# A change to a kernel

A Trainium2 kernel in Tile for eight cores. Each change is traced through the code before it is run; then its result is given, and at the end why.

## The inputs

From the reference program:

~~~python
D_MODEL = 1024
BATCH = 1
SEQ = 512
DEPTH = 1
ML_HEADS = 4
ML_HEAD_DIM = 128
ML_WIDTH = ML_HEADS * ML_HEAD_DIM
ML_CHUNK = 128
CONV_WIDTH = 4
ATT_Q_HEADS = 8
ATT_KV_HEADS = 2
ATT_HEAD_DIM = 64
ATT_WIDTH = ATT_Q_HEADS * ATT_HEAD_DIM
ATT_KV_WIDTH = ATT_KV_HEADS * ATT_HEAD_DIM
WINDOW = 128
ROPE_THETA = 10000.0
D_MIX = ML_WIDTH + ATT_WIDTH
COL_SIZES = (2 * ML_WIDTH, ML_WIDTH, ML_WIDTH, ML_HEADS, ML_HEADS, ATT_WIDTH, ATT_KV_WIDTH, ATT_KV_WIDTH)
SPLIT_POINTS = tuple(sum(COL_SIZES[:i + 1]) for i in range(len(COL_SIZES) - 1))
D_IN_PROJ = sum(COL_SIZES)
N_GROUPS = 4
EXPERTS_PER_GROUP = 8
N_EXPERTS = N_GROUPS * EXPERTS_PER_GROUP
TOP_K_INNER = 2
D_EXPERT = 256
LN_EPS = 1e-5
ALPHA = (2.0 * DEPTH) ** 0.25
BETA = (8.0 * DEPTH) ** -0.25
kernel_name = "hymba_mlstm_swa_hiermoe_deepnorm"
~~~

The reference program's inputs, by name, type and shape, before any split over the cores:

~~~text
x: bfloat16 [1, 512, 1024]
w_in: bfloat16 [1, 1024, 2824]
conv_w: bfloat16 [1, 4, 1024]
conv_b: bfloat16 [1, 1024]
mlstm_gate_bias: bfloat16 [1, 2, 4]
mlstm_norm_w: bfloat16 [1, 512]
attn_sinks: bfloat16 [1, 8]
w_out: bfloat16 [1, 1024, 1024]
ln1_w: bfloat16 [1, 1024]
ln1_b: bfloat16 [1, 1024]
w_group_router: bfloat16 [1, 1024, 4]
b_group_router: bfloat16 [1, 4]
w_expert_router: bfloat16 [1, 1024, 32]
b_expert_router: bfloat16 [1, 32]
w_exp_gate: bfloat16 [1, 32, 1024, 256]
w_exp_up: bfloat16 [1, 32, 1024, 256]
w_exp_down: bfloat16 [1, 32, 256, 1024]
ln2_w: bfloat16 [1, 1024]
ln2_b: bfloat16 [1, 1024]
~~~

## The kernel

This version passes the check below. Parts that the changes do not touch are left out, as marked.

~~~python
import math
import ml_dtypes
import numpy as np
import concourse.bass as bass
from concourse import mybir
AL = mybir.AluOpType
AF = mybir.ActivationFunctionType
BF = mybir.dt.bfloat16
F32 = mybir.dt.float32
ALPHA = 2.0 ** 0.25
EPS = 1e-5
CAP = 64
GROUPS = [list(range(8))]
def input_shard_spec():
    e = ("core_a", "core_b", "hbm")
    return {
        "w_exp_gate": (None, e, None, None),
        "w_exp_up": (None, e, None, None),
        "w_exp_down": (None, e, None, None),
    }
def _constants():
    ident = np.eye(128, dtype=np.float32)
    rot = np.zeros((128, 128), np.float32)
    for m in range(128):
        if m % 64 < 32:
            rot[m + 32, m] = -1.0
        else:
            rot[m - 32, m] = 1.0
    k, m = np.meshgrid(np.arange(128), np.arange(128), indexing="ij")
    strict = (k < m).astype(np.float32)
    fold = np.zeros((128, 4, 64), np.float32)
    for s in range(4):
        for p in range(16):
            fold[p::16, s, 16 * s + p] = 1.0
    cb = np.concatenate([ident, rot, strict, np.ones((128, 128), np.float32), fold.reshape(128, 256), np.repeat(np.eye(128, 4, dtype=np.float32), 64, 1)], 1)
    pair = 0.5 * (k % 64 == m % 64)
    iota = np.tile(np.arange(CAP, dtype=np.float32)[None] + 1, (128, 1))
    tie = np.tile(0.125 * np.arange(4, dtype=np.float32)[None], (128, 1))
    quad = 0.25 * (k % 32 == m % 32)
    cf = np.concatenate([ident, (k <= m).astype(np.float32), pair, iota, iota + CAP, tie, quad], 1).astype(np.float32)
    hd = np.arange(128) % 32
    inv = (10000.0 ** (-np.arange(32, dtype=np.float32) / np.float32(32))).astype(np.float32)[hd]
    pos = np.arange(640, dtype=np.float32) - 128
    ang = inv[:, None] * pos[None, :]
    cs = np.stack([np.cos(ang), np.sin(ang)], 1).astype(np.float32)
    i = np.arange(64)[:, None]
    j = np.arange(192)[None, :]
    band = (j <= i + 128) & (j > i)
    am = np.zeros((8, 128, 192), np.float32)
    for c in range(8):
        ok = band & (64 * c - 128 + j >= 0)
        am[c] = np.tile(np.where(ok, 0.0, -1e9), (2, 1))
# ... lines 53 to 62 left out
def kernel(tc, ins, outs):
# ... lines 64 to 66 left out
    cf_d = nc.inline_tensor(cf_, name="kcf")
# ... lines 68 to 70 left out
    ):
        n_names = [0]
        def T(shape, dt=BF, name=None, tag=None):
            n_names[0] += 1
            tag = tag or name or f"t{n_names[0]}"
            return sb.tile(shape, dt, name=f"{tag}_{n_names[0]}", tag=tag)
        def PS(shape=(128, 512), dt=F32, name=None):
            n_names[0] += 1
            return pp.tile(list(shape), dt, name=name or f"p{n_names[0]}", tag="bank")
        V, S, G, P = nc.vector, nc.scalar, nc.gpsimd, nc.tensor
        fill = T([128, 512], BF, "fill")
        V.memset(fill[:], 0.0)
        cb = T([128, 1024], BF, "cb")
        cf = T([128, 644], F32, "cf")
        x_sb = T([128, 4, 1024], BF, "x_sb")
        D = nc.sync
        D.dma_start(out=x_sb[:, 0], in_=ins["x"][0, 0:128, :])
        S.dma_start(out=cb[:], in_=cb_d[:, :])
        for c in range(1, 4):
            D.dma_start(out=x_sb[:, c], in_=ins["x"][0, 128 * c : 128 * c + 128, :])
        D.dma_start(out=cf[:], in_=cf_d[:, :])
        pid = nc.partition_id()
        hh = pid // 2
        jj = pid % 2
        ident, rotm, strict, ones_b = (cb[:, 128 * q : 128 * q + 128] for q in range(4))
        fold = cb[:, 512:768].rearrange("p (s m) -> p s m", s=4)
        identf, utri, pairm = (cf[:, 128 * q : 128 * q + 128] for q in range(3))
        tie, quadm = cf[:, 512:516], cf[:, 516:644]
        W = ins["w_in"][0].rearrange("(k p) n -> p k n", p=128)
        wgt = T([128, 8, 8], BF, "wgt")
        wA = T([128, 8, 768], BF, "wA")
# ... lines 102 to 105 left out
        D.dma_start(out=wgt[:], in_=W[:, :, 2048:2056])
        gball = T([1, 2, 4], BF, "gball")
        G.dma_start(out=gball[:], in_=ins["mlstm_gate_bias"][:, :, :])
        rows = T([9, 128], BF, "rows")
        D.dma_start(out=rows[0:4, :], in_=ins["conv_w"][0, :, bass.ds(hh * 128, 128)])
        D.dma_start(out=rows[4:8, :], in_=ins["conv_w"][0, :, bass.ds(hh * 128 + 512, 128)])
        D.dma_start(out=rows[8:9, :], in_=ins["mlstm_norm_w"][:, bass.ds(hh * 128, 128)])
        cbias = T([1, 2, 128], BF, "cbias")
        D.dma_start(out=cbias[:], in_=ins["conv_b"].rearrange("o (a n) -> o a n", a=2)[:, :, bass.ds(hh * 128, 128)])
        D.dma_start(out=wv[:, :, 0:128], in_=W[:, :, bass.ds(hh * 128 + 1024, 128)])
        D.dma_start(out=wk[:], in_=W[:, :, bass.ds(hh * 128 + 512, 128)])
        per = T([128, 640], BF, "per")
        D.dma_start(out=per[:], in_=per_d[bass.ds(pid, 1), :, :].squeeze(0))
        cs = per[:, 0:384].rearrange("p (a t) -> p a t", a=2)
        amask, cmask = per[:, 384:576], per[:, 576:640]
        D.dma_start(out=wA[:], in_=W[:, :, 2056:2824])
        D.dma_start(out=wq[:], in_=W[:, :, bass.ds(hh * 128, 128)])
        D.dma_start(out=wo[:], in_=W[:, :, bass.ds(hh * 128 + 1536, 128)])
        wout = T([128, 8, 1024], BF, "wout")
        WO = ins["w_out"][0]
        D.dma_start(out=wout[0:64, 4:8, :], in_=WO[512:768, :].rearrange("(q p) n -> p q n", p=64))
        D.dma_start(out=wout[64:128, 4:8, :], in_=WO[768:1024, :].rearrange("(q p) n -> p q n", p=64))
        D.dma_start(out=wout[:, 0:4, :], in_=WO[0:512, :].rearrange("(q p) n -> p q n", p=128))
# ... lines 129 to 136 left out
        lnrow = T([4, 1024], BF, "lnrow")
# ... lines 138 to 141 left out
        wd = T([128, 4, 2, 1024], BF, "wd")
        eld = []
# ... lines 144 to 151 left out
        ones_r = T([1, 512], BF, "ones_r")
# ... lines 153 to 155 left out
        onesf = T([128, 128], F32, "onesf")
        V.memset(onesf[:], 1.0)
        zrow = T([1, 512], F32, "zrow")
        V.memset(zrow[:], 0.0)
        mhalf = T([128, 2], F32, "mhalf")
        V.memset(mhalf[:], -0.5)
        ukp = T([128, 516], BF, "ukp")
        V.memset(ukp[:, 0:4], 0.0)
        snd = T([128, 8, 64], BF, "snd")
        V.memset(snd[:], 0.0)
        epsr = T([1, 3], F32, "epsr")
        V.memset(epsr[:], 0.0)
        V.memset(epsr[:, 1:2], EPS / ALPHA**2)
        S.preload_act_table_set("natural_log_exp_and_others")
        def warm(n, cols=512):
            if n == 0:
                return
            pf = PS()
            for _ in range(n):
                P.matmul(pf[:, 0:cols], lhsT=fill[:, 0:128], rhs=fill[:, 0:cols], start=True, stop=True, skip_group_check=True)
# ... lines 176 to 215 left out
        S.activation(ga[:], gf, AF.Abs)
        S.activation(ga[:], ga[:], AF.Exp, scale=-1.0)
        S.activation(ga[:], ga[:], AF.Ln, bias=1.0)
        gt = T([1, 4], F32, "gt")
        S.activation(gt[:], ga[0:1, :], AF.Tanh)
        lf = T([128, 4], F32, "lf")
        V.scalar_tensor_tensor(lf[:], gf, 0.0, ga[:], AL.min, AL.subtract)
        pr = PS((128, 16), BF)
        P.transpose(pr[:, 0:9], rows[:, :], ident[0:9, 0:9])
        ccol = T([128, 9], F32, "ccol")
        V.tensor_copy(ccol[:], pr[:, 0:9])
        nwh = T([128, 1], F32, "nwh")
        V.tensor_scalar_mul(nwh[:], ccol[:, 8:9], 0.5 / ALPHA)
        diag = T([128, 8, 128], BF, "diag")
        for q in (4, 5, 6, 7, 0, 1, 2, 3):
            G.tensor_scalar_mul(diag[:, q], ident, ccol[:, q : q + 1])
        wr = T([128, 8, 36], BF, "wr")
        brow = T([1, 36], BF, "brow")
        G.dma_start(out=wr[:, :, 0:4], in_=ins["w_group_router"][0].rearrange("(k p) n -> p k n", p=128))
        G.dma_start(out=wr[:, :, 4:36], in_=ins["w_expert_router"][0].rearrange("(k p) n -> p k n", p=128))
        G.dma_start(out=brow[:, 0:4], in_=ins["b_group_router"][:, :])
        G.dma_start(out=brow[:, 4:36], in_=ins["b_expert_router"][:, :])
        pk = PS()
        for k in range(8):
            P.matmul(pk[:], lhsT=wk[:, k, :], rhs=xT[:, k, 128:640], start=(k == 0), stop=(k == 7))
        S.copy(ukp[:, 4:516], pk[:])
        pb = PS((128, 4))
        P.matmul(pb[:], lhsT=utri, rhs=lf[:], start=True, stop=False, skip_group_check=True)
        for c in range(3):
            P.matmul(
                pb[:, c + 1 : 4],
                lhsT=onesf[:],
                rhs=lf[:, c : c + 1].to_broadcast([128, 3 - c]),
                start=False,
                stop=(c == 2),
                skip_group_check=True,
            )
        bsb = T([128, 4], F32, "bsb")
        g4 = T([128, 4], F32, "g4")
        gbias = T([128, 4], F32, "gbias")
        V.tensor_tensor(g4[:], gi, pb[:], AL.subtract)
        V.tensor_copy(bsb[:], pb[:])
        LC = math.log(0.25 * 128.0 ** -0.5)
        V.tensor_scalar_add(gbias[:], g4[:], LC)
        pgr = PS((1, 512))
        pbr = PS((1, 512))
# ... lines 262 to 266 left out
        V.tensor_tensor_scan(mrow[:], pgr[:], zrow[:], 0.0, AL.max, AL.max)
        nmq = T([1, 4, 64], BF, "nmq")
        nmb = T([1, 4, 64], F32, "nmb")
        mrow4 = mrow[:].rearrange("o (i t) -> o i t", t=128)
        pbr4 = pbr[:].rearrange("o (i t) -> o i t", t=128)
        V.tensor_scalar_mul(nmq[:], mrow4[:, :, bass.ds(jj * 64, 64)], -1.0)
        V.tensor_tensor(nmb[:], nmq[:], pbr4[:, :, bass.ds(jj * 64, 64)], AL.subtract)
        lnp = T([128, 2, 512], BF, "lnp")
        lnq = T([128, 2, 256], BF, "lnq")
        for q in range(4):
            pl_ = PS()
            w_ = 64 if q < 2 else 32
            for n in range(128 // w_):
                P.matmul(
                    pl_[w_ * n : w_ * n + w_, 0 : 8 * w_],
                    lhsT=cb[0:4, 768 + 64 * q : 768 + 64 * q + w_],
                    rhs=lnrow[:, 8 * w_ * n : 8 * w_ * n + 8 * w_],
                    start=True,
                    stop=True,
                    skip_group_check=True,
                    tile_position=(0, w_ * n),
                )
            S.copy(lnp[:, q] if q < 2 else lnq[:, q - 2], pl_[:, 0 : 8 * w_])
        pkc = PS()
        for t in range(4):
            P.matmul(pkc[:], lhsT=diag[:, 4 + t], rhs=ukp[:, 1 + t : 513 + t], start=(t == 0), stop=False)
        P.matmul(pkc[:], lhsT=cbias[0:1, 1], rhs=ones_r[:], start=False, stop=True)
        kT = T([128, 512], BF, "kT")
        tk = T([128, 512], F32, "tk")
        S.activation(tk[:], pkc[:], AF.Tanh, scale=0.5)
        V.scalar_tensor_tensor(kT[:], tk[:], 1.0, pkc[:], AL.add, AL.mult)
        segs = [(0, 0, 256), (0, 256, 192), (1, 0, 128), (1, 128, 64)]
        pE = [PS(), PS()]
        esb = T([128, 2, 448], F32, "esb")
        for c, (bk, o, n) in enumerate(segs):
            P.matmul(pE[bk][:, o : o + n], lhsT=ones_r[:, 0:128], rhs=nmq[:, c:4, :], start=True, stop=False, skip_group_check=True)
            P.matmul(pE[bk][:, o : o + 64], lhsT=ident, rhs=cmask, start=False, stop=True, skip_group_check=True)
        for c, (bk, o, n) in enumerate(segs):
            S.activation(esb[:, bk, o : o + n], pE[bk][:, o : o + n], AF.Exp, bias=gbias[:, c : c + 1])
        pm = PS((128, 2))
        for ip in range(2):
            P.matmul(pm[:, ip : ip + 1], lhsT=nmb[:, 2 * ip : 2 * ip + 2, :], rhs=onesf[0:1, 0:1], start=True, stop=True)
        em = T([128, 2], F32, "em")
        S.activation(em[:], pm[:], AF.Exp)
        pqk = PS((128, 448))
        for p in range(4):
            for k in range(8):
# ... lines 314 to 344 left out
        r2 = T([128, 448], BF, "r2")
        qkr = T([128, 448], BF, "qkr")
        def rope_mul(out, src, tab):
            t3 = cs[:, tab, 128:192].unsqueeze(1).to_broadcast([128, 4, 64])
            V.tensor_tensor(out[:, 0:256].rearrange("p (q t) -> p q t", t=64), src[:, 0:256].rearrange("p (q t) -> p q t", t=64), t3, AL.mult)
            V.tensor_tensor(out[:, 256:448], src[:, 256:448], cs[:, tab, :], AL.mult)
        rope_mul(r1, qk, 0)
        rope_mul(r2, prot, 1)
        V.tensor_tensor(qkr[:], r1[:], r2[:], AL.add)
        pqc = PS((128, 4, 64))
        for t in range(4):
            P.matmul(pqc[:], lhsT=diag[:, t], rhs=uq[:, :, 1 + t : 65 + t], start=(t == 0), stop=False)
        P.matmul(pqc[:], lhsT=cbias[0:1, 0], rhs=ones_r[:, 0:256], start=False, stop=True)
        qT = T([128, 4, 64], BF, "qT")
        tq = T([128, 4, 64], F32, "tq")
        S.activation(tq[:], pqc[:], AF.Tanh, scale=0.5)
        V.scalar_tensor_tensor(qT[:], tq[:], 1.0, pqc[:], AL.add, AL.mult)
        pa = [PS((128, 2, 192)), PS((128, 2, 192))]
        for p in range(4):
            for u in range(2):
                r = slice(64 * u, 64 * u + 64)
                P.matmul(pa[p // 2][r, p % 2], lhsT=qkr[r, 64 * p : 64 * p + 64], rhs=qkr[r, 256:448], start=True, stop=False, skip_group_check=True, tile_position=(64 * u, 64 * u))
            P.matmul(pa[p // 2][:, p % 2], lhsT=ident, rhs=amask, start=False, stop=True, skip_group_check=True)
        pS = [PS(), PS()]
        wsb = T([128, 2, 448], BF, "wsb")
        for c, (bk, o, n) in enumerate(segs):
            P.matmul(pS[bk][:, o : o + n], lhsT=kT[:, 128 * c : 128 * c + 128], rhs=qT[:, c:4, :], start=True, stop=True, skip_group_check=True)
        V.tensor_tensor(wsb[:, 0, 0:448], esb[:, 0, 0:448], pS[0][:, 0:448], AL.mult)
        V.tensor_tensor(wsb[:, 1, 0:192], esb[:, 1, 0:192], pS[1][:, 0:192], AL.mult)
        pog = PS((128, 2, 128))
        for ip in range(2):
            for k in range(8):
                for u in range(2):
# ... lines 378 to 404 left out
        for ip in range(2):
# ... lines 406 to 416 left out
        for ip in range(2):
# ... lines 418 to 433 left out
        for p in range(4):
            S.activation(pr_sb[:, p], pa[p // 2][:, p % 2], AF.Exp, bias=nmx[:, p : p + 1], scale=0.125, accum_out=ssum[:, p : p + 1])
        V.scalar_tensor_tensor(ssum[:], ssum[:], ALPHA, esk[:], AL.mult, AL.add)
        rs = T([128, 4], F32, "rs")
        V.reciprocal(rs[:], ssum[:])
        prn = T([128, 4, 192], BF, "prn")
        for p in range(4):
            V.tensor_scalar_mul(prn[:, p], pr_sb[:, p], rs[:, p : p + 1])
        warm(4)
        pt1 = PS((128, 4, 128), BF)
        pt2 = PS((64, 4, 128), BF)
        for p in range(4):
            P.transpose(pt1[:, p], prn[:, p, 0:128], ident)
            P.transpose(pt2[:, p], prn[:, p, 128:192], ident)
        ptA = T([128, 4, 128], BF, "ptA")
        ptB = T([64, 4, 128], BF, "ptB")
        V.tensor_copy(ptA[:], pt1[:])
        S.copy(ptB[:], pt2[:])
        pht = PS((128, 4, 64), BF)
        for ip in range(2):
# ... lines 454 to 457 left out
        with tc.collective(replica_groups=GROUPS, shared_outs=[rcv[:]], sems=1) as cc:
            (sem,) = cc.sems
            inc = cc.remote_dma_broadcast_einops(rcv[:], snd[:], remote_sem=sem, rearrange="R p S f -> S p R f")
            cc.wait_inc(sem, inc, acquire=[rcv[:]])
        po = PS((128, 4, 64))
        for u in range(2):
# ... lines 464 to 469 left out
        py = PS()
        def oproj(k, f, first, last):
            for n in range(2):
                P.matmul(
                    py[64 * n : 64 * n + 64, :],
                    lhsT=f,
                    rhs=wout[:, k, 512 * n : 512 * n + 512],
                    start=first,
                    stop=last,
                    skip_group_check=True,
                    tile_position=(0, 64 * n),
                )
# ... lines 482 to 511 left out
        x1 = T([128, 512], BF, "x1")
        layer_norm(py[:], pairm, lnp[:, 0], lnp[:, 1], x1[:], (3, 5))
        xg = T([128, 4, 1024], BF, "xg")
        with tc.collective(replica_groups=GROUPS, shared_outs=[xg[:]], sems=1) as cc:
            (sem,) = cc.sems
            inc = 0
            for n in range(2):
# ... lines 519 to 524 left out
                )
            cc.wait_inc(sem, inc, acquire=[xg[:]])
        px = PS((128, 4, 128), BF)
        for t in range(4):
# ... lines 529 to 536 left out
        L = T([64, 36], F32, "L")
# ... lines 538 to 557 left out
        V.tensor_scalar_mul(nv1[:], top[:, 0:1], -1.0)
        ee = T([64, 32], F32, "ee")
        S.activation(ee[:], Em[:], AF.Exp, bias=nv1[:])
        es = T([64, 1], F32, "es")
        V.scalar_tensor_tensor(ee[:], Em[:], top[:, 1:2], ee[:], AL.is_ge, AL.mult, accum_out=es[:])
        V.tensor_tensor(es[:], es[:], gs[:], AL.mult)
        V.reciprocal(es[:], es[:])
        comb = T([64, 32], BF, "comb")
        comb_op = V.tensor_scalar_mul(comb[:], ee[:], es[:])
        cg = T([128, 4, 32], BF, "cg")
        with tc.collective(replica_groups=GROUPS, shared_outs=[cg[:]], sems=1) as cc:
            (sem,) = cc.sems
            inc = cc.remote_dma_broadcast_einops(cg[:], comb[:], remote_sem=sem, repeat="R (s p) f -> S (R p) s f", sizes={"s": 4})
            cc.wait_inc(sem, inc, acquire=[cg[:]])
        sync = mybir.DependencyInfo(mybir.DependencyClass.Sync, mybir.DependencyReason.DATA)
        for q, (a_, b_) in enumerate(zip(eld, eld[3:])):
            tc.add_manual_dep(b_.ins, a_.ins.name, sync, reason="three loads in flight")
        tc.add_manual_dep(eld[2].ins, snd_op.ins.name, sync, reason="behind the mixer exchange")
        tc.add_manual_dep(eld[8].ins, comb_op.ins.name, sync, reason="behind the router's exchange")
        warm(6)
        wc = T([128, 4, 4], BF, "wc")
        V.tensor_copy(wc[:], cg[:, :, bass.ds(pid * 4, 4)])
        msk = T([128, 4, 4], BF, "msk")
        V.tensor_single_scalar(msk[:], wc[:], 0.0, AL.is_gt)
        prk = PS((128, 4, 4))
        P.matmul(prk[:], lhsT=strict, rhs=msk[:], start=True, stop=False, skip_group_check=True)
        for s in range(3):
            P.matmul(
                prk[:, s + 1 : 4],
                lhsT=ones_b,
                rhs=msk[:, s : s + 1, :].to_broadcast([128, 3 - s, 4]),
                start=False,
                stop=(s == 2),
                skip_group_check=True,
            )
        val = T([128, 4, 4], F32, "val")
        valb = T([128, 4, 4], BF, "valb")
        V.scalar_tensor_tensor(valb[:], prk[:], 1.0, msk[:], AL.add, AL.mult)
        V.scalar_tensor_tensor(val[:], prk[:], 1.0, msk[:], AL.add, AL.mult)
        pcn = PS((128, 16))
        P.matmul(pcn[:], lhsT=ones_b, rhs=msk[:], start=True, stop=True)
        def gather(sel, xe):
            for d2 in range(4):
                pg = PS((128, 2, 256))
                for q in range(2):
                    d = 2 * d2 + q
                    for s in range(4):
                        P.matmul(pg[:, q], lhsT=xg[:, s, 128 * d : 128 * d + 128], rhs=sel[:, s], start=(s == 0), stop=(s == 3), skip_group_check=True)
                if d2 % 2 == 0:
                    V.tensor_copy(xe[:, 2 * d2 : 2 * d2 + 2], pg[:])
                else:
                    S.copy(xe[:, 2 * d2 : 2 * d2 + 2], pg[:])
        def slot_select():
            sel = T([128, 4, 4, CAP], BF, "sel", tag="mrow")
            for s in range(4):
                V.tensor_tensor(
                    sel[:, s],
                    iob[:, 0:1].to_broadcast([128, 4, CAP]),
                    valb[:, s].unsqueeze(2).to_broadcast([128, 4, CAP]),
                    AL.is_equal,
                )
            return sel
        def slot_transpose(sel):
            selT = T([128, 2, 512], BF, "selT", tag="zrow")
            for st in range(2):
# ... lines 623 to 637 left out
        def gate_up(blocks, tag):
# ... lines 639 to 657 left out
            return hT
        def expert_pair(xe, st):
            es_ = (2 * st, 2 * st + 1)
            return gate_up([(wg[:, e], wu[:, e], xe[:, :, 64 * e : 64 * e + 64]) for e in es_], str(st))
        def down_pair(hT, wsl, osb, st):
            for n in range(2):
                pd = PS()
# ... lines 665 to 677 left out
                else:
                    S.activation(osb[:, st, 512:1024], pd[:], AF.Copy, scale=wsl[:, st : st + 1])
        def scatter(selT, osb, n, s, last=True):
            pyy = PS()
            for st in range(2):
                P.matmul(
                    pyy[:],
                    lhsT=selT[:, st, 128 * s : 128 * s + 128],
                    rhs=osb[:, st, 512 * n : 512 * n + 512],
                    start=(st == 0),
                    stop=(last and st == 1),
                    skip_group_check=True,
                )
            return pyy
        sel = slot_select()
        warm(4)
        xe = T([128, 8, 256], BF, "xe")
        gather(sel, xe)
        cnt = T([128, 4], F32, "cnt")
        V.reduce_sum(cnt[:], pcn[:].rearrange("p (s e) -> p e s", e=4), mybir.AxisListType.X)
        cnt2 = T([128, 4], F32, "cnt2")
        V.tensor_tensor(cnt2[:], cnt[:], tie, AL.add)
        cmx = T([128, 1], F32, "cmx")
        V.reduce_max(cmx[:], cnt2[:], mybir.AxisListType.X)
        oh = T([128, 4], F32, "oh")
        V.tensor_single_scalar(oh[:], cnt2[:], cmx[:], AL.is_ge)
        ohi = T([1, 4], F32, "ohi")
        V.scalar_tensor_tensor(ohi[:], tie[0:1, :], 8.0, oh[0:1, :], AL.mult, AL.mult)
        eidx = T([1, 1], mybir.dt.int32, "eidx")
        with nc.allow_low_precision("small exact integer"):
            V.reduce_sum(eidx[:], ohi[:], mybir.AxisListType.X)
        ev = nc.values_load(eidx[0:1, 0:1], engines=[mybir.EngineType.SP], min_val=0, max_val=3)
        wg5 = T([128, 8, 256], BF, "wg5", tag="xT")
        wu5 = T([128, 8, 256], BF, "wu5", tag="xq")
        wd5 = T([128, 2, 1024], BF, "wd5")
        for t_, nm in ((wg5, "w_exp_gate"), (wu5, "w_exp_up"), (wd5, "w_exp_down")):
            D.dma_start(out=t_[:], in_=ins[nm][0, bass.ds(ev, 1)].rearrange("e (k p) n -> p (e k) n", p=128))
        ohb = oh[:].unsqueeze(1).to_broadcast([128, 4, 4])
        vo = T([128, 4, 4], F32, "vo")
# ... lines 717 to 721 left out
        for u in range(2):
            V.tensor_tensor(
                sel5[:, :, u],
                iob[:, 1:2].to_broadcast([128, 4, CAP]),
                val5[:].unsqueeze(2).to_broadcast([128, 4, CAP]),
                AL.is_equal,
            )
        wo5 = T([128, 4, 4], BF, "wo5")
        wc5 = T([128, 4], BF, "wc5")
        V.tensor_tensor(wo5[:], wc[:], ohb, AL.mult)
        with nc.allow_low_precision("one nonzero term"):
            V.reduce_sum(wc5[:], wo5[:], mybir.AxisListType.X)
        xe5 = T([128, 8, CAP], BF, "xe5")
        pg5 = PS((128, 8, CAP))
        for d in range(8):
            for s in range(4):
                P.matmul(pg5[:, d], lhsT=xg[:, s, 128 * d : 128 * d + 128], rhs=sel5[:, s, 0], start=(s == 0), stop=(s == 3), skip_group_check=True)
        S.copy(xe5[:], pg5[:])
        hT0 = expert_pair(xe, 0)
        selT, wsl = slot_transpose(sel)
        hT1 = expert_pair(xe, 1)
        selT5 = T([128, 512], BF, "selT5")
        pst5 = PS((128, 512), BF)
# ... lines 745 to 770 left out
        ys = T([128, 4, 1024], BF, "ys", tag="x_sb")
        yr = T([128, 4, 1024], BF, "yr", tag="wA")
        for s in range(4):
            pyy = [scatter(selT, osb, n, s, last=False) for n in range(2)]
            for n in range(2):
                r = slice(64 * n, 64 * n + 64)
                P.matmul(pyy[n][:], lhsT=selT5[r, 128 * s : 128 * s + 128], rhs=osb5[r, :], start=False, stop=True, skip_group_check=True, tile_position=(64 * n, 0))
            V.tensor_copy(ys[:, s, 0:512], pyy[0][:])
            S.copy(ys[:, s, 512:1024], pyy[1][:])
        V.scalar_tensor_tensor(cnt[:], oh[:], -float(CAP), cnt[:], AL.mult, AL.add)
        V.reduce_max(cmx[:], cnt[:], mybir.AxisListType.X)
        stp = T([1, 8], F32, "stp")
        V.tensor_scalar(stp[:], cf[0:1, 384:392], -1.0, float(CAP), AL.add, AL.mult)
        V.tensor_single_scalar(stp[:], stp[:], cmx[0:1, :], AL.is_lt)
        nblk = T([1, 1], mybir.dt.int32, "nblk")
        with nc.allow_low_precision("small exact integer"):
            V.reduce_sum(nblk[:], stp[:], mybir.AxisListType.X)
        V.scalar_tensor_tensor(val[:], ohb, -float(CAP), val[:], AL.mult, AL.add)
        nr = nc.values_load(nblk[0:1, 0:1], min_val=0, max_val=8)
        with tc.If(nr > 1):
            with tc.For_i(1, nr):
                V.tensor_scalar_add(val[:], val[:], -float(CAP))
                V.tensor_copy(valb[:], val[:])
                sel = slot_select()
                gather(sel, xe)
                selT, wsl = slot_transpose(sel)
                for st in range(2):
                    hT = expert_pair(xe, st)
                    down_pair(hT, wsl, osb, st)
                for n in range(2):
                    for s in range(4):
                        pyy = scatter(selT, osb, n, s)
                        V.tensor_tensor(ys[:, s, 512 * n : 512 * n + 512], ys[:, s, 512 * n : 512 * n + 512], pyy[:], AL.add)
        pz = []
        for h in range(2):
            z = PS((128, 256))
            for q in range(4):
                P.matmul(
                    z[32 * q : 32 * q + 32, :],
                    lhsT=ident[:, 64 * (q // 2) + 32 * h : 64 * (q // 2) + 32 * h + 32],
                    rhs=x1[:, 256 * (q % 2) : 256 * (q % 2) + 256],
                    start=True,
                    stop=False,
                    skip_group_check=True,
                    tile_position=(0, 32 * q),
                )
            pz.append(z)
        with tc.collective(replica_groups=GROUPS, shared_outs=[yr[:]], sems=2) as cc:
            incs = []
            for h in range(2):
                hs = slice(2 * h, 2 * h + 2)
                incs.append(
                    cc.remote_dma_broadcast_einops(
                        yr[:, hs], ys[:, hs], remote_sem=cc.sems[h], rearrange="R (S p) s f -> S (R p) s f", sizes={"S": 8}
                    )
                )
            for h in range(2):
                cc.wait_inc(cc.sems[h], incs[h], acquire=[yr[:, 2 * h : 2 * h + 2]])
        fa = T([64, 8, 1024], BF, "fa", tag="wout")
        with tc.collective(replica_groups=GROUPS, shared_outs=[fa[:]], sems=2) as cc:
            incs = []
            for h in range(2):
                for s in (2 * h, 2 * h + 1):
# ... lines 834 to 854 left out
            for h in range(2):
                cc.wait_inc(cc.sems[h], incs[h], acquire=[fa[32 * h : 32 * h + 32]])
        for h in range(2):
            r = slice(32 * h, 32 * h + 32)
            D.dma_start(out=outs[0][0].rearrange("(r p) f -> p r f", r=8)[r], in_=fa[r])
~~~

## The check

Each version is built for the chip and then run in the instruction-level simulator with its race detector on. The run must end, and the outputs must be finite and agree with the reference within bounds. A version can fail by a data race, a semaphore race, a deadlock, NaN or inf, wrong values, a read of memory that it has not written, or a refusal by the build. The simulator fills memory that was never written with NaN and refuses most reads of bytes that still belong to an earlier tile. Tile gives a tile its slot at its first write; tiles of one tag take their slots in the order in which the code first writes them, while other ready work may be reordered; a deadlock over slots is found when the kernel is built.

## Change 1, to the kernel above

~~~diff
--- before.py
+++ after.py
@@ -35,7 +35,7 @@
     cb = np.concatenate([ident, rot, strict, np.ones((128, 128), np.float32), fold.reshape(128, 256), np.repeat(np.eye(128, 4, dtype=np.float32), 64, 1)], 1)
     pair = 0.5 * (k % 64 == m % 64)
     iota = np.tile(np.arange(CAP, dtype=np.float32)[None] + 1, (128, 1))
-    tie = np.tile(0.125 * np.arange(4, dtype=np.float32)[None], (128, 1))
+    tie = np.tile(0.125 * (np.arange(32, dtype=np.float32) % 4)[None], (128, 1))
     quad = 0.25 * (k % 32 == m % 32)
     cf = np.concatenate([ident, (k <= m).astype(np.float32), pair, iota, iota + CAP, tie, quad], 1).astype(np.float32)
     hd = np.arange(128) % 32
@@ -81,21 +81,20 @@
         fill = T([128, 512], BF, "fill")
         V.memset(fill[:], 0.0)
         cb = T([128, 1024], BF, "cb")
-        cf = T([128, 644], F32, "cf")
+        cf = T([128, 672], F32, "cf")
         x_sb = T([128, 4, 1024], BF, "x_sb")
         D = nc.sync
         D.dma_start(out=x_sb[:, 0], in_=ins["x"][0, 0:128, :])
         S.dma_start(out=cb[:], in_=cb_d[:, :])
         for c in range(1, 4):
             D.dma_start(out=x_sb[:, c], in_=ins["x"][0, 128 * c : 128 * c + 128, :])
-        D.dma_start(out=cf[:], in_=cf_d[:, :])
         pid = nc.partition_id()
         hh = pid // 2
         jj = pid % 2
         ident, rotm, strict, ones_b = (cb[:, 128 * q : 128 * q + 128] for q in range(4))
         fold = cb[:, 512:768].rearrange("p (s m) -> p s m", s=4)
         identf, utri, pairm = (cf[:, 128 * q : 128 * q + 128] for q in range(3))
-        tie, quadm = cf[:, 512:516], cf[:, 516:644]
+        tie, quadm = cf[:, 512:544], cf[:, 544:672]
         W = ins["w_in"][0].rearrange("(k p) n -> p k n", p=128)
         wgt = T([128, 8, 8], BF, "wgt")
         wA = T([128, 8, 768], BF, "wA")
@@ -113,6 +112,7 @@
         cbias = T([1, 2, 128], BF, "cbias")
         D.dma_start(out=cbias[:], in_=ins["conv_b"].rearrange("o (a n) -> o a n", a=2)[:, :, bass.ds(hh * 128, 128)])
         D.dma_start(out=wv[:, :, 0:128], in_=W[:, :, bass.ds(hh * 128 + 1024, 128)])
+        D.dma_start(out=cf[:], in_=cf_d[:, :])
         D.dma_start(out=wk[:], in_=W[:, :, bass.ds(hh * 128 + 512, 128)])
         per = T([128, 640], BF, "per")
         D.dma_start(out=per[:], in_=per_d[bass.ds(pid, 1), :, :].squeeze(0))
@@ -163,6 +163,8 @@
         V.memset(ukp[:, 0:4], 0.0)
         snd = T([128, 8, 64], BF, "snd")
         V.memset(snd[:], 0.0)
+        zero4 = T([128, 4], F32, "zero4")
+        V.memset(zero4[:], 0.0)
         epsr = T([1, 3], F32, "epsr")
         V.memset(epsr[:], 0.0)
         V.memset(epsr[:, 1:2], EPS / ALPHA**2)
@@ -220,6 +222,8 @@
         S.activation(gt[:], ga[0:1, :], AF.Tanh)
         lf = T([128, 4], F32, "lf")
         V.scalar_tensor_tensor(lf[:], gf, 0.0, ga[:], AL.min, AL.subtract)
+        lfs = T([128, 4], F32, "lfs")
+        V.tensor_tensor_scan(lfs[:], lf[:], zero4[:], 0.0, AL.add, AL.add)
         pr = PS((128, 16), BF)
         P.transpose(pr[:, 0:9], rows[:, :], ident[0:9, 0:9])
         ccol = T([128, 9], F32, "ccol")
@@ -241,15 +245,7 @@
         S.copy(ukp[:, 4:516], pk[:])
         pb = PS((128, 4))
         P.matmul(pb[:], lhsT=utri, rhs=lf[:], start=True, stop=False, skip_group_check=True)
-        for c in range(3):
-            P.matmul(
-                pb[:, c + 1 : 4],
-                lhsT=onesf[:],
-                rhs=lf[:, c : c + 1].to_broadcast([128, 3 - c]),
-                start=False,
-                stop=(c == 2),
-                skip_group_check=True,
-            )
+        P.matmul(pb[:, 1:4], lhsT=onesf[:], rhs=lfs[:, 0:3], start=False, stop=True, skip_group_check=True)
         bsb = T([128, 4], F32, "bsb")
         g4 = T([128, 4], F32, "g4")
         gbias = T([128, 4], F32, "gbias")
@@ -271,43 +267,6 @@
         pbr4 = pbr[:].rearrange("o (i t) -> o i t", t=128)
         V.tensor_scalar_mul(nmq[:], mrow4[:, :, bass.ds(jj * 64, 64)], -1.0)
         V.tensor_tensor(nmb[:], nmq[:], pbr4[:, :, bass.ds(jj * 64, 64)], AL.subtract)
-        lnp = T([128, 2, 512], BF, "lnp")
-        lnq = T([128, 2, 256], BF, "lnq")
-        for q in range(4):
-            pl_ = PS()
-            w_ = 64 if q < 2 else 32
-            for n in range(128 // w_):
-                P.matmul(
-                    pl_[w_ * n : w_ * n + w_, 0 : 8 * w_],
-                    lhsT=cb[0:4, 768 + 64 * q : 768 + 64 * q + w_],
-                    rhs=lnrow[:, 8 * w_ * n : 8 * w_ * n + 8 * w_],
-                    start=True,
-                    stop=True,
-                    skip_group_check=True,
-                    tile_position=(0, w_ * n),
-                )
-            S.copy(lnp[:, q] if q < 2 else lnq[:, q - 2], pl_[:, 0 : 8 * w_])
-        pkc = PS()
-        for t in range(4):
-            P.matmul(pkc[:], lhsT=diag[:, 4 + t], rhs=ukp[:, 1 + t : 513 + t], start=(t == 0), stop=False)
-        P.matmul(pkc[:], lhsT=cbias[0:1, 1], rhs=ones_r[:], start=False, stop=True)
-        kT = T([128, 512], BF, "kT")
-        tk = T([128, 512], F32, "tk")
-        S.activation(tk[:], pkc[:], AF.Tanh, scale=0.5)
-        V.scalar_tensor_tensor(kT[:], tk[:], 1.0, pkc[:], AL.add, AL.mult)
-        segs = [(0, 0, 256), (0, 256, 192), (1, 0, 128), (1, 128, 64)]
-        pE = [PS(), PS()]
-        esb = T([128, 2, 448], F32, "esb")
-        for c, (bk, o, n) in enumerate(segs):
-            P.matmul(pE[bk][:, o : o + n], lhsT=ones_r[:, 0:128], rhs=nmq[:, c:4, :], start=True, stop=False, skip_group_check=True)
-            P.matmul(pE[bk][:, o : o + 64], lhsT=ident, rhs=cmask, start=False, stop=True, skip_group_check=True)
-        for c, (bk, o, n) in enumerate(segs):
-            S.activation(esb[:, bk, o : o + n], pE[bk][:, o : o + n], AF.Exp, bias=gbias[:, c : c + 1])
-        pm = PS((128, 2))
-        for ip in range(2):
-            P.matmul(pm[:, ip : ip + 1], lhsT=nmb[:, 2 * ip : 2 * ip + 2, :], rhs=onesf[0:1, 0:1], start=True, stop=True)
-        em = T([128, 2], F32, "em")
-        S.activation(em[:], pm[:], AF.Exp)
         pqk = PS((128, 448))
         for p in range(4):
             for k in range(8):
@@ -351,6 +310,36 @@
         rope_mul(r1, qk, 0)
         rope_mul(r2, prot, 1)
         V.tensor_tensor(qkr[:], r1[:], r2[:], AL.add)
+        pkc = PS()
+        for t in range(4):
+            P.matmul(pkc[:], lhsT=diag[:, 4 + t], rhs=ukp[:, 1 + t : 513 + t], start=(t == 0), stop=False)
+        P.matmul(pkc[:], lhsT=cbias[0:1, 1], rhs=ones_r[:], start=False, stop=True)
+        kT = T([128, 512], BF, "kT")
+        tk = T([128, 512], F32, "tk")
+        S.activation(tk[:], pkc[:], AF.Tanh, scale=0.5)
+        V.scalar_tensor_tensor(kT[:], tk[:], 1.0, pkc[:], AL.add, AL.mult)
+        lnp = T([128, 2, 512], BF, "lnp")
+        lnq = T([128, 2, 256], BF, "lnq")
+        for q in range(4):
+            pl_ = PS()
+            w_ = 64 if q < 2 else 32
+            for n in range(128 // w_):
+                P.matmul(
+                    pl_[w_ * n : w_ * n + w_, 0 : 8 * w_],
+                    lhsT=cb[0:4, 768 + 64 * q : 768 + 64 * q + w_],
+                    rhs=lnrow[:, 8 * w_ * n : 8 * w_ * n + 8 * w_],
+                    start=True,
+                    stop=True,
+                    skip_group_check=True,
+                    tile_position=(0, w_ * n),
+                )
+            S.copy(lnp[:, q] if q < 2 else lnq[:, q - 2], pl_[:, 0 : 8 * w_])
+        pa = [PS((128, 2, 192)), PS((128, 2, 192))]
+        for p in range(4):
+            for u in range(2):
+                r = slice(64 * u, 64 * u + 64)
+                P.matmul(pa[p // 2][r, p % 2], lhsT=qkr[r, 64 * p : 64 * p + 64], rhs=qkr[r, 256:448], start=True, stop=False, skip_group_check=True, tile_position=(64 * u, 64 * u))
+            P.matmul(pa[p // 2][:, p % 2], lhsT=ident, rhs=amask, start=False, stop=True, skip_group_check=True)
         pqc = PS((128, 4, 64))
         for t in range(4):
             P.matmul(pqc[:], lhsT=diag[:, t], rhs=uq[:, :, 1 + t : 65 + t], start=(t == 0), stop=False)
@@ -359,12 +348,19 @@
         tq = T([128, 4, 64], F32, "tq")
         S.activation(tq[:], pqc[:], AF.Tanh, scale=0.5)
         V.scalar_tensor_tensor(qT[:], tq[:], 1.0, pqc[:], AL.add, AL.mult)
-        pa = [PS((128, 2, 192)), PS((128, 2, 192))]
-        for p in range(4):
-            for u in range(2):
-                r = slice(64 * u, 64 * u + 64)
-                P.matmul(pa[p // 2][r, p % 2], lhsT=qkr[r, 64 * p : 64 * p + 64], rhs=qkr[r, 256:448], start=True, stop=False, skip_group_check=True, tile_position=(64 * u, 64 * u))
-            P.matmul(pa[p // 2][:, p % 2], lhsT=ident, rhs=amask, start=False, stop=True, skip_group_check=True)
+        segs = [(0, 0, 256), (0, 256, 192), (1, 0, 128), (1, 128, 64)]
+        pE = [PS(), PS()]
+        esb = T([128, 2, 448], F32, "esb")
+        for c, (bk, o, n) in enumerate(segs):
+            P.matmul(pE[bk][:, o : o + n], lhsT=ones_r[:, 0:128], rhs=nmq[:, c:4, :], start=True, stop=False, skip_group_check=True)
+            P.matmul(pE[bk][:, o : o + 64], lhsT=ident, rhs=cmask, start=False, stop=True, skip_group_check=True)
+        for c, (bk, o, n) in enumerate(segs):
+            S.activation(esb[:, bk, o : o + n], pE[bk][:, o : o + n], AF.Exp, bias=gbias[:, c : c + 1])
+        pm = PS((128, 2))
+        for ip in range(2):
+            P.matmul(pm[:, ip : ip + 1], lhsT=nmb[:, 2 * ip : 2 * ip + 2, :], rhs=onesf[0:1, 0:1], start=True, stop=True)
+        em = T([128, 2], F32, "em")
+        S.activation(em[:], pm[:], AF.Exp)
         pS = [PS(), PS()]
         wsb = T([128, 2, 448], BF, "wsb")
         for c, (bk, o, n) in enumerate(segs):
@@ -439,7 +435,7 @@
         prn = T([128, 4, 192], BF, "prn")
         for p in range(4):
             V.tensor_scalar_mul(prn[:, p], pr_sb[:, p], rs[:, p : p + 1])
-        warm(4)
+        warm(8)
         pt1 = PS((128, 4, 128), BF)
         pt2 = PS((64, 4, 128), BF)
         for p in range(4):
@@ -563,22 +559,22 @@
         V.tensor_tensor(es[:], es[:], gs[:], AL.mult)
         V.reciprocal(es[:], es[:])
         comb = T([64, 32], BF, "comb")
-        comb_op = V.tensor_scalar_mul(comb[:], ee[:], es[:])
+        V.tensor_scalar_mul(comb[:], ee[:], es[:])
         cg = T([128, 4, 32], BF, "cg")
         with tc.collective(replica_groups=GROUPS, shared_outs=[cg[:]], sems=1) as cc:
             (sem,) = cc.sems
             inc = cc.remote_dma_broadcast_einops(cg[:], comb[:], remote_sem=sem, repeat="R (s p) f -> S (R p) s f", sizes={"s": 4})
             cc.wait_inc(sem, inc, acquire=[cg[:]])
+        warm(13)
+        wc = T([128, 4, 4], BF, "wc")
+        V.tensor_copy(wc[:], cg[:, :, bass.ds(pid * 4, 4)])
+        msk = T([128, 4, 4], BF, "msk")
+        msk_op = V.tensor_single_scalar(msk[:], wc[:], 0.0, AL.is_gt)
         sync = mybir.DependencyInfo(mybir.DependencyClass.Sync, mybir.DependencyReason.DATA)
         for q, (a_, b_) in enumerate(zip(eld, eld[3:])):
             tc.add_manual_dep(b_.ins, a_.ins.name, sync, reason="three loads in flight")
         tc.add_manual_dep(eld[2].ins, snd_op.ins.name, sync, reason="behind the mixer exchange")
-        tc.add_manual_dep(eld[8].ins, comb_op.ins.name, sync, reason="behind the router's exchange")
-        warm(6)
-        wc = T([128, 4, 4], BF, "wc")
-        V.tensor_copy(wc[:], cg[:, :, bass.ds(pid * 4, 4)])
-        msk = T([128, 4, 4], BF, "msk")
-        V.tensor_single_scalar(msk[:], wc[:], 0.0, AL.is_gt)
+        tc.add_manual_dep(eld[8].ins, msk_op.ins.name, sync, reason="behind the router's exchange")
         prk = PS((128, 4, 4))
         P.matmul(prk[:], lhsT=strict, rhs=msk[:], start=True, stop=False, skip_group_check=True)
         for s in range(3):
@@ -594,8 +590,10 @@
         valb = T([128, 4, 4], BF, "valb")
         V.scalar_tensor_tensor(valb[:], prk[:], 1.0, msk[:], AL.add, AL.mult)
         V.scalar_tensor_tensor(val[:], prk[:], 1.0, msk[:], AL.add, AL.mult)
-        pcn = PS((128, 16))
-        P.matmul(pcn[:], lhsT=ones_b, rhs=msk[:], start=True, stop=True)
+        ma = T([128, 4, 32], BF, "ma")
+        V.tensor_single_scalar(ma[:], cg[:], 0.0, AL.is_gt)
+        pcn = PS((128, 128))
+        P.matmul(pcn[:], lhsT=ones_b, rhs=ma[:], start=True, stop=True)
         def gather(sel, xe):
             for d2 in range(4):
                 pg = PS((128, 2, 256))
@@ -693,16 +691,18 @@
         warm(4)
         xe = T([128, 8, 256], BF, "xe")
         gather(sel, xe)
-        cnt = T([128, 4], F32, "cnt")
-        V.reduce_sum(cnt[:], pcn[:].rearrange("p (s e) -> p e s", e=4), mybir.AxisListType.X)
-        cnt2 = T([128, 4], F32, "cnt2")
+        cnt = T([128, 32], F32, "cnt")
+        V.reduce_sum(cnt[:], pcn[:].rearrange("p (s e) -> p e s", e=32), mybir.AxisListType.X)
+        cnt2 = T([128, 32], F32, "cnt2")
         V.tensor_tensor(cnt2[:], cnt[:], tie, AL.add)
-        cmx = T([128, 1], F32, "cmx")
-        V.reduce_max(cmx[:], cnt2[:], mybir.AxisListType.X)
+        cmx = T([128, 8], F32, "cmx")
+        V.reduce_max(cmx[:], cnt2[:].rearrange("p (c e) -> p c e", e=4), mybir.AxisListType.X)
+        oha = T([128, 8, 4], F32, "oha")
+        V.tensor_tensor(oha[:], cnt2[:].rearrange("p (c e) -> p c e", e=4), cmx[:].unsqueeze(2).to_broadcast([128, 8, 4]), AL.is_ge)
         oh = T([128, 4], F32, "oh")
-        V.tensor_single_scalar(oh[:], cnt2[:], cmx[:], AL.is_ge)
+        V.tensor_copy(oh[:], oha[:, bass.ds(pid, 1), :].squeeze(1))
         ohi = T([1, 4], F32, "ohi")
-        V.scalar_tensor_tensor(ohi[:], tie[0:1, :], 8.0, oh[0:1, :], AL.mult, AL.mult)
+        V.scalar_tensor_tensor(ohi[:], tie[0:1, 0:4], 8.0, oh[0:1, :], AL.mult, AL.mult)
         eidx = T([1, 1], mybir.dt.int32, "eidx")
         with nc.allow_low_precision("small exact integer"):
             V.reduce_sum(eidx[:], ohi[:], mybir.AxisListType.X)
@@ -731,6 +731,17 @@
         V.tensor_tensor(wo5[:], wc[:], ohb, AL.mult)
         with nc.allow_low_precision("one nonzero term"):
             V.reduce_sum(wc5[:], wo5[:], mybir.AxisListType.X)
+        rem = T([1, 32], F32, "rem")
+        V.scalar_tensor_tensor(rem[:], oha[0:1].rearrange("p c e -> p (c e)"), -float(CAP), cnt[0:1, :], AL.mult, AL.add)
+        rmx = T([1, 1], F32, "rmx")
+        V.reduce_max(rmx[:], rem[:], mybir.AxisListType.X)
+        stp = T([1, 8], F32, "stp")
+        V.tensor_scalar(stp[:], cf[0:1, 384:392], -1.0, float(CAP), AL.add, AL.mult)
+        V.tensor_single_scalar(stp[:], stp[:], rmx[:], AL.is_lt)
+        nblk = T([1, 1], mybir.dt.int32, "nblk")
+        with nc.allow_low_precision("small exact integer"):
+            V.reduce_sum(nblk[:], stp[:], mybir.AxisListType.X)
+        nr = nc.values_load(nblk[0:1, 0:1], min_val=0, max_val=8)
         xe5 = T([128, 8, CAP], BF, "xe5")
         pg5 = PS((128, 8, CAP))
         for d in range(8):
@@ -777,17 +788,35 @@
                 P.matmul(pyy[n][:], lhsT=selT5[r, 128 * s : 128 * s + 128], rhs=osb5[r, :], start=False, stop=True, skip_group_check=True, tile_position=(64 * n, 0))
             V.tensor_copy(ys[:, s, 0:512], pyy[0][:])
             S.copy(ys[:, s, 512:1024], pyy[1][:])
-        V.scalar_tensor_tensor(cnt[:], oh[:], -float(CAP), cnt[:], AL.mult, AL.add)
-        V.reduce_max(cmx[:], cnt[:], mybir.AxisListType.X)
-        stp = T([1, 8], F32, "stp")
-        V.tensor_scalar(stp[:], cf[0:1, 384:392], -1.0, float(CAP), AL.add, AL.mult)
-        V.tensor_single_scalar(stp[:], stp[:], cmx[0:1, :], AL.is_lt)
-        nblk = T([1, 1], mybir.dt.int32, "nblk")
-        with nc.allow_low_precision("small exact integer"):
-            V.reduce_sum(nblk[:], stp[:], mybir.AxisListType.X)
-        V.scalar_tensor_tensor(val[:], ohb, -float(CAP), val[:], AL.mult, AL.add)
-        nr = nc.values_load(nblk[0:1, 0:1], min_val=0, max_val=8)
+        pz = []
+        for h in range(2):
+            z = PS((128, 256))
+            for q in range(4):
+                P.matmul(
+                    z[32 * q : 32 * q + 32, :],
+                    lhsT=ident[:, 64 * (q // 2) + 32 * h : 64 * (q // 2) + 32 * h + 32],
+                    rhs=x1[:, 256 * (q % 2) : 256 * (q % 2) + 256],
+                    start=True,
+                    stop=False,
+                    skip_group_check=True,
+                    tile_position=(0, 32 * q),
+                )
+            pz.append(z)
+        with tc.collective(replica_groups=GROUPS, shared_outs=[yr[:]], sems=2) as cc:
+            incs = []
+            for h in range(2):
+                hs = slice(2 * h, 2 * h + 2)
+                incs.append(
+                    cc.remote_dma_broadcast_einops(
+                        yr[:, hs], ys[:, hs], remote_sem=cc.sems[h], rearrange="R (S p) s f -> S (R p) s f", sizes={"S": 8}
+                    )
+                )
+            for h in range(2):
+                cc.wait_inc(cc.sems[h], incs[h], acquire=[yr[:, 2 * h : 2 * h + 2]])
         with tc.If(nr > 1):
+            ysx = T([128, 4, 1024], BF, "ysx", tag="wout")
+            V.memset(ysx[:], 0.0)
+            V.scalar_tensor_tensor(val[:], ohb, -float(CAP), val[:], AL.mult, AL.add)
             with tc.For_i(1, nr):
                 V.tensor_scalar_add(val[:], val[:], -float(CAP))
                 V.tensor_copy(valb[:], val[:])
@@ -800,32 +829,13 @@
                 for n in range(2):
                     for s in range(4):
                         pyy = scatter(selT, osb, n, s)
-                        V.tensor_tensor(ys[:, s, 512 * n : 512 * n + 512], ys[:, s, 512 * n : 512 * n + 512], pyy[:], AL.add)
-        pz = []
-        for h in range(2):
-            z = PS((128, 256))
-            for q in range(4):
-                P.matmul(
-                    z[32 * q : 32 * q + 32, :],
-                    lhsT=ident[:, 64 * (q // 2) + 32 * h : 64 * (q // 2) + 32 * h + 32],
-                    rhs=x1[:, 256 * (q % 2) : 256 * (q % 2) + 256],
-                    start=True,
-                    stop=False,
-                    skip_group_check=True,
-                    tile_position=(0, 32 * q),
-                )
-            pz.append(z)
-        with tc.collective(replica_groups=GROUPS, shared_outs=[yr[:]], sems=2) as cc:
-            incs = []
-            for h in range(2):
-                hs = slice(2 * h, 2 * h + 2)
-                incs.append(
-                    cc.remote_dma_broadcast_einops(
-                        yr[:, hs], ys[:, hs], remote_sem=cc.sems[h], rearrange="R (S p) s f -> S (R p) s f", sizes={"S": 8}
-                    )
-                )
-            for h in range(2):
-                cc.wait_inc(cc.sems[h], incs[h], acquire=[yr[:, 2 * h : 2 * h + 2]])
+                        V.tensor_tensor(ysx[:, s, 512 * n : 512 * n + 512], ysx[:, s, 512 * n : 512 * n + 512], pyy[:], AL.add)
+            yrx = T([128, 4, 1024], BF, "yrx", tag="wd")
+            with tc.collective(replica_groups=GROUPS, shared_outs=[yrx[:]], sems=1) as cc:
+                (sem,) = cc.sems
+                inc = cc.remote_dma_broadcast_einops(yrx[:], ysx[:], remote_sem=sem, rearrange="R (S p) s f -> S (R p) s f", sizes={"S": 8})
+                cc.wait_inc(sem, inc, acquire=[yrx[:]])
+            V.tensor_tensor(yr[:], yr[:], yrx[:], AL.add)
         fa = T([64, 8, 1024], BF, "fa", tag="wout")
         with tc.collective(replica_groups=GROUPS, shared_outs=[fa[:]], sems=2) as cc:
             incs = []
~~~

### Trace

1. The diff in order.
 - `tie` becomes 32 columns (0.125 × e mod 4); `cf` goes from 644 to 672 columns; `quadm` moves to 544:672.
 - The `cf` load moves behind the first `wv` load.
 - New `zero4` and `lfs`; three `pb` matmuls become one on `lfs[:, 0:3]`.
 - The `lnp`/`lnq`, `pkc`/`kT`, `pE`/`esb` and `pm`/`em` blocks move down, and `pa` moves up; all use the PSUM tag "bank".
 - `warm(4)` becomes 8 and `warm(6)` becomes 13.
 - `eld[8]` is tied to `msk_op`, not `comb_op`.
 - New `ma` [128,4,32]; `pcn` [128,128]; `cnt`, `cnt2` [128,32]; `cmx` [128,8]; `oha` [128,8,4]; `oh` is now a slice of `oha`.
 - `nblk` and `nr` come earlier, from `rem` and `rmx` over 32 experts.
 - `pz` and the `yr` exchange move above `tc.If(nr > 1)`.
 - Inside the If: `ysx` (tag "wout"), the `val` correction, `yrx` (tag "wd"), a collective, and an add into `yr`.

2. Columns of `cf`: 128 + 128 + 128 + 64 + 64 + 32 + 128 = 672. Iota stays at 384:448, so `cf[0:1, 384:392]` is still 1..8; `tie` is 512:544 and `quadm` 544:672. All agree.

3. Does anything read `cf` before the moved load? The printed lines between the two places issue loads of `wgt`, `gball`, `rows`, `cbias` and `wv`, and form views `identf, utri, pairm`, which read no bytes. Lines 102 to 105 are left out. The first printed engine read of `cf` is `lhsT=utri`, later, and Tile derives that wait from the tile's access history.

4. The scan: state = (lf_c + state) + 0, so `lfs` = [l0, l0+l1, l0+l1+l2, all]. The old loop added onesᵀl0 to columns 1..3, onesᵀl1 to 2..3, and onesᵀl2 to 3. The new matmul adds onesᵀ(l0), onesᵀ(l0+l1) and onesᵀ(l0+l1+l2) to columns 1, 2 and 3. The sums are identical. The first matmul has `start=True` over columns 0:4, so the second finds its bits set and adds. `zero4` is memset first; both scan inputs start at partition 0, so the two-quadrant hazard of the Vector engine is absent.

5. Moved mixer blocks: producers before readers? `kT` needs `diag`, `ukp`, `cbias`, `ones_r`, all earlier. `qkr` is added above `pa`. `pE` needs `nmq`, `cmask`, `gbias`; `pm` needs `nmb`; `esb` is written before the `wsb` multiplies. `segs` is defined just before `pE`, its first printed use. Lines 314 to 344 are left out, so whether they name a moved tile is not visible.

6. Can bank slots jam? Each release of `pkc`, `pl_`, `pE` or `pm` depends on a Tanh, copy or Exp whose inputs are written earlier, with no later bank needed. `pa` holds two banks until the softmax Exp, across `pqc`, `pE`, `pm`, `pS` and `pog`. At `pS` the tiles necessarily open are `pa` (2) and `pS` (2), since `pE` and `pm` can drain. Old order also had `pa` open through `pS`. No cycle appears.

7. `eld[8]` behind `msk_op`: could `msk` itself need `eld[8]`? `msk` reads `wc`, from `cg`, from `comb`; none reads an expert weight. The edge points one way. `eld[8]` would jam a queue only if placed ahead of the exchange there, but the edge makes the scheduler order it after `msk_op`. Chained `eld[11]` follows the same way.

8. Counts: `pcn` = ones × `ma`, 128 fp32 columns = 512 bytes, one bank. `p (s e) -> p e s` with e=32 sums the four s blocks into 32 totals. `cnt2` adds 0 to 0.375 per group of four, so integer counts stay ordered and ties go to the last expert, as with four columns. `oha` compares against an exact copy of the maximum, giving one 1 per group. `oh` takes row `pid`; experts of core pid are 4·pid..4·pid+3, matching `cg[:, :, bass.ds(pid * 4, 4)]`. `ohi` uses `tie[0:1, 0:4]`·8 = 0..3.

9. Does `nr` agree across the cores? It must, since a collective now sits inside the If. `cg` is the broadcast of every core's `comb`, so `ma`, `cnt`, `oha`, `rem` and `rmx` see all 32 experts and contain no `pid`. Example: largest remaining count 70 gives steps 0 < 70 and 64 < 70, so `nr` = 2 on all eight cores. A core with nothing left runs its trip with empty selections and sends zeros. This closes the question of one core entering alone.

10. `val`: old order subtracted CAP·oh, then CAP per trip. The new order does the same at the top of the If. First trip: non-top experts see rank − 64, the top one rank − 128, matching the 128 slots already served. The `val` readers before the If now see the uncorrected value, as they did.

11. `ysx`: `V.memset(ysx[:], 0.0)` precedes the accumulations. Its 8 KiB fit in `wout`'s 16 KiB slot. `wout`'s readers are the output projections, long before. `ys` is no longer written after the `yr` send, so the moved send races with nothing.

12. `yrx` with tag "wd": 8 KiB into a 16 KiB slot. `wd` belongs to the outer level; `down_pair` is partly left out but presumably reads it inside the For loop. Does the slot free before `yrx`'s first write? That write comes after the loop, in the same If, and no later line names `wd`. All its accessors therefore precede `yrx`. Whether a tile made outside an If can be released inside one is unprinted. Peers write `yrx` remotely, which the collective must hold until `shared_outs` is ready, as for `yr`.

13. `fa` (tag "wout") follows `ysx` in code order. `ysx`'s last reader is the exchange in the If, before `fa`.

14. `pz` held across the If: two banks, group open with `start=True, stop=False`. Loop matmuls use other banks, and a start clears bits only in its own 2 KiB bank, so the partial sums survive. The printed loop code needs few at once: one `pg` at a time and one `pyy`. `gate_up` and `slot_transpose` are left out, so their exact need is unknown.

15. `V.tensor_tensor(yr[:], yr[:], yrx[:], AL.add)` comes after both waits with `acquire`, and before the `fa` block that consumes `yr`. Operands are SBUF bf16, starting at partition 0. Legal.

16. Space: `cf` grows by 112 bytes and the new small tiles total roughly a kilobyte per partition. The whole cannot be formed from the printed lines.

17. Weighing: no certain fault emerges. The riskiest new access is the exchange of `yrx` inside the If. Uniform entry is closed by `rem` being built from all 32 counts. The remaining doubt is the release of `wd` inside the If, which would show as a slot deadlock at build. The forecast is a pass.

Verdict before the run: it passes the check (chance of passing: 66 in 100).

### Result

The version deadlocked.

~~~text
concourse.bass_interp.DeadlockException: Deadlock detected!
Tile p228_1317 (needed by I-1294, BassTileConditionalBlock from kernel.py::816) is waiting for a slot of tag 'bank' of pool 'ps' (bufs=8); only 2 of that tag's slots are held (by p224_1278, p225_1283), but this control-flow block can't start until as many are free as its body uses.
If the tiles on a line above must be live at the same time, raise bufs= for their tag or give some of them another tag.
Core 0, ins I-1585, InstRemoteDMABroadcastHostgenTriggerAnt from kernel.py::840 deadlocked waiting for instruction I-1579, InstRemoteDMABroadcastHostgenTriggerAnt from kernel.py::834 to start in instruction I-1585
Core 0, ins I-1585, InstRemoteDMABroadcastHostgenTriggerAnt from kernel.py::840 deadlocked waiting for instruction I-1294, BassTileConditionalBlock from kernel.py::816 to start in instruction I-1585
Core 0, ins I-1585, InstRemoteDMABroadcastHostgenTriggerAnt from kernel.py::840 deadlocked waiting for instruction I-1296, InstMemset from kernel.py::818 to start in instruction I-1585
Core 0, ins I-1585, InstRemoteDMABroadcastHostgenTriggerAnt from kernel.py::840 deadlocked waiting for instruction I-1582, InstRemoteWaitInc from kernel.py::837 to start in instruction I-1585
Core 0, ins I-1586, InstRegisterAlu from kernel.py::840 deadlocked waiting for instruction I-1581, InstRemoteDMABroadcastHostgenTriggerAnt from kernel.py::836 to start in instruction I-1586
Core 0, ins I-1586, InstRegisterAlu from kernel.py::840 deadlocked waiting for instruction I-1585, InstRemoteDMABroadcastHostgenTriggerAnt from kernel.py::840 to start in instruction I-1586
Core 0, ins I-1586, InstRegisterAlu from kernel.py::840 deadlocked waiting for instruction I-1580, InstRegisterAlu from kernel.py::834 to start in instruction I-1586
Core 0, ins I-1587, InstMatmult from kernel.py::845 deadlocked waiting for instruction I-1583, InstTensorTensor from kernel.py::838 to complete in instruction I-1587
[cut]
~~~

## Trying a fix

The message says the block at line 816, `tc.If(nr > 1)`, cannot start until as many `bank` slots are free as its body uses. `p224` and `p225` are the two `z` tiles of `pz`; `p228` follows `ysx` (226) and `sel` (227), so it is the first `pg` inside. With 8 slots and 2 held, 6 are free. `gather` alone writes four banks and `scatter` eight. The accumulation of `pz` is closed only after the If, likely in the left-out `fa` lines, so neither side can move. Moving `pz` above the If set this off; it has to follow the If. `yrx` wants the `wd` slot inside the If, while `down_pair` likely reads `wd` there too. The slot of `ys`, tag `x_sb`, holds 8 KiB and is finished with before the If.

~~~diff
--- before.py
+++ after.py
@@ -789,18 +789,4 @@
             V.tensor_copy(ys[:, s, 0:512], pyy[0][:])
             S.copy(ys[:, s, 512:1024], pyy[1][:])
-        pz = []
-        for h in range(2):
-            z = PS((128, 256))
-            for q in range(4):
-                P.matmul(
-                    z[32 * q : 32 * q + 32, :],
-                    lhsT=ident[:, 64 * (q // 2) + 32 * h : 64 * (q // 2) + 32 * h + 32],
-                    rhs=x1[:, 256 * (q % 2) : 256 * (q % 2) + 256],
-                    start=True,
-                    stop=False,
-                    skip_group_check=True,
-                    tile_position=(0, 32 * q),
-                )
-            pz.append(z)
         with tc.collective(replica_groups=GROUPS, shared_outs=[yr[:]], sems=2) as cc:
             incs = []
@@ -831,5 +817,5 @@
                         pyy = scatter(selT, osb, n, s)
                         V.tensor_tensor(ysx[:, s, 512 * n : 512 * n + 512], ysx[:, s, 512 * n : 512 * n + 512], pyy[:], AL.add)
-            yrx = T([128, 4, 1024], BF, "yrx", tag="wd")
+            yrx = T([128, 4, 1024], BF, "yrx", tag="x_sb")
             with tc.collective(replica_groups=GROUPS, shared_outs=[yrx[:]], sems=1) as cc:
                 (sem,) = cc.sems
@@ -837,4 +823,18 @@
                 cc.wait_inc(sem, inc, acquire=[yrx[:]])
             V.tensor_tensor(yr[:], yr[:], yrx[:], AL.add)
+        pz = []
+        for h in range(2):
+            z = PS((128, 256))
+            for q in range(4):
+                P.matmul(
+                    z[32 * q : 32 * q + 32, :],
+                    lhsT=ident[:, 64 * (q // 2) + 32 * h : 64 * (q // 2) + 32 * h + 32],
+                    rhs=x1[:, 256 * (q % 2) : 256 * (q % 2) + 256],
+                    start=True,
+                    stop=False,
+                    skip_group_check=True,
+                    tile_position=(0, 32 * q),
+                )
+            pz.append(z)
         fa = T([64, 8, 1024], BF, "fa", tag="wout")
         with tc.collective(replica_groups=GROUPS, shared_outs=[fa[:]], sems=2) as cc:
~~~

With `pz` below the If, as in the passing kernel, all 8 banks can be free when the block starts. `yrx` takes 8 KiB in the equal `x_sb` slot after `ys`, whose last reader is the earlier exchange, so no space is added and `wd` stays valid through the loop. The remaining risk is a second fault in the collective inside the If, which no run has yet reached. A pass is more likely than not. Chance of passing: 77 in 100.

The patched version passed the check.

The patched version passed, which confirms the `pz` placement; it was not run on a chip. It cures the bank fault and gives up `pz` ahead of the `yr` exchange. The `yrx` hunk rests on a guess at left-out lines, and no run tested it alone. "so neither side can move" is false: the patch moves `pz`. "`scatter` eight" counts eight calls of one bank each.

## Why change 1 failed

The deciding rule is in the message: this control-flow block can't start until as many slots of tag 'bank' are free as its body uses. It is not served tile by tile. The block still waited with six banks free, so its body counts as using more than six; no figure is printed. The body's printed lines make 16 `PS` calls per trip, yet in the passing versions the block starts with 8 slots, so the number of calls is not the number of slots. The two `z` tiles hold their banks at the entry. No printed line reads them; their reader stands among the left-out lines below the block. They cannot be freed before the block and the block cannot start before they are freed, which is the cycle. Before the change `pz` was first written below the If, so it held no bank at the entry.

On a chip. The build stops while the instructions are being ordered, so no program exists and nothing reaches a chip.

The trace in hindsight. Step 14 visited the right place and closed it wrongly: "The printed loop code needs few at once: one `pg` at a time and one `pyy`." It assumed that banks are claimed tile by tile inside the If, as in straight-line code. Listing each bank open at `with tc.If(nr > 1):` beside the body's printed `PS` calls (4 in `gather`, 4 in two `down_pair`, 8 in the `scatter` loops) would have shown the danger.

Step 17 kept a slot deadlock as the remaining doubt, but on tag "wd" (step 12). Its "no certain fault emerges" and its forecast of a pass are false: the bank fault was certain once `pz` stood above the If. The printed message names only tag 'bank', and the patched version changed both places at once, so nothing shown confirms or excludes a fault on "wd". The column, scan and count arithmetic of steps 2, 4 and 8 recounts correctly.

To carry over. When a change moves a tile's first write, in PSUM or SBUF, above a Tile If or loop while its reader stays below, weigh the slots of its tag held at the block's entry against those the whole body uses, not those live at one moment inside it. The block's entry jams only if fewer slots stay free than the body uses.
